# A change to a kernel

A Trainium2 kernel in raw Bass. Each change is traced through the code before it is run; then its result is given, and at the end why.

## The inputs

From the reference program:

~~~python
D_MODEL = 1024
BATCH = 1
SEQ = 1024
DEPTH = 1
DEC_BATCH = 8
DEC_SEQ = 4
PAST_LEN = 1024
PAGE_SIZE = 128
HEAD_DIM = 64
NSA_HEADS = 8
FOX_HEADS = 8
MIX_WIDTH = (NSA_HEADS + FOX_HEADS) * HEAD_DIM
NSA_KV_HEADS = 2
NSA_GROUP = NSA_HEADS // NSA_KV_HEADS
CMP_BLOCK = 32
CMP_STRIDE = 16
CMP_HIDDEN = 2 * HEAD_DIM
SLC_BLOCK = 64
N_SELECT = 16
WINDOW = 512
T5_BUCKETS = 32
T5_EXACT = T5_BUCKETS // 2
T5_MAX_DIST = 128
D_FF = -(-8 * D_MODEL // (3 * 256)) * 256
Q_BLOCK = 128
NORM_EPS = 1e-6
NEG_INF = -1e30
FORCE_SCORE = 1e4
FORGET_BIAS_INIT = 3.0
IN_SIZES = (NSA_HEADS * HEAD_DIM,) + (NSA_KV_HEADS * HEAD_DIM,) * 6 + (3 * NSA_HEADS,) + (FOX_HEADS * HEAD_DIM,) * 3 + (FOX_HEADS,)
IN_COLS = sum(IN_SIZES)
kernel_name = 'nsa_fox_hybrid_step'
_drawn_inputs = setup_inputs
def setup_inputs(seed: int = 0) -> dict:
    key = jax.random.key(seed)
    ks = jax.random.split(key, 32)
    def nrm(k, shape, scale=1.0):
        return scale * jax.random.normal(k, shape, jnp.float32)
    def gain(k, shape):
        return 1.0 + nrm(k, shape, 0.05)
    n_pages = PAST_LEN // PAGE_SIZE
    n_pool = (5 * DEC_BATCH * n_pages) // 4
    n_win = min(WINDOW, PAST_LEN)
    page_table = jax.random.permutation(ks[6], n_pool)[: DEC_BATCH * n_pages].reshape(DEC_BATCH, n_pages).astype(jnp.int32)
    return {
        'x_prompt': nrm(ks[0], (BATCH, SEQ, D_MODEL)),
        'x_sample': nrm(ks[1], (DEC_BATCH, DEC_SEQ, D_MODEL)),
        'cache_nsa_kv': nrm(ks[2], (DEPTH, n_pool, PAGE_SIZE, 4, NSA_KV_HEADS, HEAD_DIM)),
        'cache_fox_kv': nrm(ks[3], (DEPTH, n_pool, PAGE_SIZE, 2, FOX_HEADS, HEAD_DIM)),
        'cache_fox_logf': jax.nn.log_sigmoid(FORGET_BIAS_INIT + nrm(ks[4], (DEPTH, n_pool, PAGE_SIZE, FOX_HEADS))),
        'state_win_kv': nrm(ks[5], (DEPTH, DEC_BATCH, n_win, 2, NSA_KV_HEADS, HEAD_DIM)),
        'page_table': page_table,
        'rel_bias': nrm(ks[7], (T5_BUCKETS, NSA_HEADS), 0.5),
        'norm_mix_pre': gain(ks[8], (DEPTH, D_MODEL)),
        'norm_mix_post': gain(ks[9], (DEPTH, D_MODEL)),
        'norm_ffn_pre': gain(ks[10], (DEPTH, D_MODEL)),
        'norm_ffn_post': gain(ks[11], (DEPTH, D_MODEL)),
        'w_in': nrm(ks[12], (DEPTH, D_MODEL, IN_COLS), D_MODEL ** -0.5),
        'b_gate': nrm(ks[13], (DEPTH, 3, NSA_HEADS), 0.1),
        'b_forget': FORGET_BIAS_INIT + nrm(ks[14], (DEPTH, FOX_HEADS), 0.5),
        'cmp_pe': nrm(ks[15], (DEPTH, 2, CMP_BLOCK, HEAD_DIM), 0.1),
        'cmp_w1': nrm(ks[16], (DEPTH, 2, CMP_BLOCK * HEAD_DIM, CMP_HIDDEN), (CMP_BLOCK * HEAD_DIM) ** -0.5),
        'cmp_w2': nrm(ks[17], (DEPTH, 2, CMP_HIDDEN, HEAD_DIM), CMP_HIDDEN ** -0.5),
        'grp_norm_nsa': gain(ks[18], (DEPTH, NSA_HEADS * HEAD_DIM)),
        'grp_norm_fox': gain(ks[19], (DEPTH, FOX_HEADS * HEAD_DIM)),
        'w_o': nrm(ks[20], (DEPTH, MIX_WIDTH, D_MODEL), MIX_WIDTH ** -0.5),
        'w_ffn_gate': nrm(ks[21], (DEPTH, D_MODEL, D_FF), D_MODEL ** -0.5),
        'w_ffn_up': nrm(ks[22], (DEPTH, D_MODEL, D_FF), D_MODEL ** -0.5),
        'w_ffn_down': nrm(ks[23], (DEPTH, D_FF, D_MODEL), D_FF ** -0.5),
    }
def setup_inputs(seed=0):
    import zlib
    import numpy as np
    out = dict(_drawn_inputs(seed))
    spreads = {}
    factors = {}
    for name, (base, spread) in spreads.items():
        noise = np.random.default_rng([zlib.crc32(name.encode()), seed]).standard_normal(out[name].shape)
        drawn = base * np.exp(spread * noise) if base else spread * noise
        out[name] = jnp.asarray(drawn.astype(out[name].dtype))
    for name, factor in factors.items():
        out[name] = (out[name] * factor).astype(out[name].dtype)
    return out
~~~

## The kernel

This version passes the check below. Parts that the changes do not touch are left out, as marked.

~~~python
import numpy as np
import concourse.bass as bass
from concourse import mybir
from contextlib import ExitStack
F32 = mybir.dt.float32
F32R = mybir.dt.float32r
I32 = mybir.dt.int32
ACT = mybir.ActivationFunctionType
ALU = mybir.AluOpType
AX = mybir.AxisListType
P = 128
D = 1024
KD = D // P
T = 1024
QT = T // P
NS, TS = 8, 4
S = NS * TS
N = T + S
NB = N // 3
DH = 64
H = 8
G, R = 2, 4
PAST = 1024
PAGE = 128
PAGES = PAST // PAGE
WIN = 512
DFF = 2816
FT = DFF // P
CB, CS = 32, 16
NC = PAST // CS - 1
# ... lines 31 to 37 left out
    def __init__(self, sem, names, rounds=1):
        self.sem, self.names, self.per = sem, list(names), len(names)
# ... lines 40 to 48 left out
    def wait(self, eng, name, i=0, back=0):
        if back and not self.slack:
            return
        eng.wait_ge(self.sem, self.at(name, i, back))
# ... lines 53 to 65 left out
        l.update(n0=n, t0=t, stored0=list(stored))
# ... lines 67 to 73 left out
PLAN, NZ, NTURN, NAT_STORED = projection_plan()
TILE = {l["name"]: l["n0"] for l in PLAN}
def program(nc, a, o, c):
# ... lines 77 to 79 left out
    with root:
        def sb(ctx, name, shape, dt=F32):
            return ctx.enter_context(nc.sbuf_tensor(name, shape, dt))
        def sem(name):
            return root.enter_context(nc.semaphore(name))
        psum = root.enter_context(nc.psum_tensor("psum", [P, 8, 512], F32))
        bank = [psum[:, i, :] for i in range(8)]
        zT = nc.dram_tensor("zT", (NZ, P, N), F32).ap()
        vw_nat = nc.dram_tensor("vw_nat", (T, P), F32).ap()
        negck = nc.dram_tensor("negck", (H, T), F32).ap()
        gfT = nc.dram_tensor("gfT", (GF, N), F32).ap()
        bias_tab = nc.dram_tensor("bias_tab", (H, P, 384), F32).ap()
        gates_dram = nc.dram_tensor("gates_dram", (3, NS, H * TS), F32).ap()
        kc_dram = nc.dram_tensor("kc_dram", (G * DH, NC), F32).ap()
        vc_dram = nc.dram_tensor("vc_dram", (NC, G * DH), F32).ap()
        x_dram = nc.dram_tensor("x_dram", (P, KD, N), F32).ap()
        x1_dram = nc.dram_tensor("x1_dram", (P, KD, N), F32).ap()
        oT_dram = nc.dram_tensor("oT_dram", (2 * H * DH, N), F32).ap()
        ident = sb(root, "ident", [P, P])
        ones = sb(root, "ones", [P, P])
        gains = sb(root, "gains", [P, 6, KD])
        eps = sb(root, "eps", [P, 1])
        gf_nat = sb(root, "gf_nat", [P, QT + 1, GF])
# ... lines 103 to 108 stand in the diff
        build_a(nc, a, o, c, env)
        build_b(nc, a, o, c, env)
        with ExitStack() as ffn:
# ... lines 112 to 123 left out
def product(nc, dst, w_hi, w_lo, x_hi, x_lo, start, stop):
    nc.tensor.matmul(dst, w_hi, x_hi, start=start, stop=False)
    nc.tensor.matmul(dst, w_hi, x_lo, start=False, stop=False)
    return nc.tensor.matmul(dst, w_lo, x_hi, start=False, stop=stop)
TURN_BANKS = (0, 1, 2, 6, 7)
EARLY = KD * N + 2 * 2 * PAGES * 2 * P
def early_tiles(nc, ctx):
    w1 = ctx.enter_context(nc.sbuf_tensor("w1", [P, 2, CB, P], F32))
# ... lines 132 to 137 left out
        src = a["cache_nsa_kv"][0, bass.ds(page_of(eng, pages, s, p), 1)].rearrange("o p a g d -> (o p) (a g d)")[:, 0:2 * P]
        eng.dma_start(chunks[:, s // 2 % 2, s % 2, p, :], src).then_inc(done, 16)
def build_a(nc, a, o, c, env):
    (y_prompt, y_sample, nsa_kv_prompt, fox_kv_prompt, logf_prompt, win_kv_prompt,
     nsa_kv_sample, fox_kv_sample, logf_sample, win_kv_sample) = o
    ident, ones, gains, gf_nat, bank = (env[k] for k in ("ident", "ones", "gains", "gf_nat", "bank"))
    eps, pages, w1, chunks = (env[k] for k in ("eps", "pages", "w1", "chunks"))
    pages_loaded, w1_loaded, chunk_loaded = (env[k] for k in ("pages_loaded", "w1_loaded", "chunk_loaded"))
    x_dram, zT, vw_nat, negck, gfT = (env[k] for k in ("x_dram", "zT", "vw_nat", "negck", "gfT"))
    sem = env["sem"]
    ctx = ExitStack()
    with ctx:
        def sb(name, shape, dt=F32):
            return ctx.enter_context(nc.sbuf_tensor(name, shape, dt))
        xT = sb("xT", [P, KD, N])
        with ExitStack() as first:
            x_nat = first.enter_context(nc.sbuf_tensor("x_nat", [P, QT, D], F32))
            xs_nat = first.enter_context(nc.sbuf_tensor("xs_nat", [S, D], F32))
# ... lines 156 to 169 left out
        x_hi = sb("x_hi", [P, KD, N], F32R)
        x_lo = sb("x_lo", [P, KD, N], F32R)
# ... lines 172 to 174 left out
        w_hi = sb("w_hi", [P, 2, KD, P], F32R)
        w_lo = sb("w_lo", [P, 2, KD, P], F32R)
# ... lines 177 to 180 left out
        ones_set = sem("ones_set")
# ... lines 182 to 187 left out
        w_split = sem("w_split")
        gf_split = sem("gf_split")
        z_done = sem("z_done")
        z_copied = sem("z_copied")
# ... lines 192 to 222 left out
                def pair(i):
                    for s in range(2):
                        n = i * 2 + (l["n0"] + s)
                        sp.wait_ge(z_copied, n + 3)
                        sp.dma_start(zT[bass.ds(n, 1)].rearrange("o p n -> p (o n)"), z_stage[:, s, :]).then_inc(zt_stored[s], 16)
                    if not l["turn"]:
                        return
                    for s in range(2):
                        m = i * 2 + (l["t0"] + s)
                        sp.wait_ge(turn_copied, m * 3 + 5)
                        done = nat_stored[s]
                        if l["name"] == "win_kv":
                            kv = s
                            sp.dma_start(win_kv_prompt[0, 0].rearrange("(t p) a g d -> p t a (g d)", p=P)[:, :, kv],
                                           nat[:, s, QT // 2:QT, :]).then_inc(done, 16)
                            sp.dma_start(win_kv_sample[0, :, WIN - TS:WIN, kv].rearrange("s t g d -> s t (g d)"),
                                           nat[0:S, s, QT, :]).then_inc(done, 16)
                            if s == 1:
                                sp.dma_start(vw_nat.rearrange("(t p) d -> p t d", p=P), nat[:, s, 0:QT, :]).then_inc(done, 16)
                        else:
                            op, os = (nsa_kv_prompt, nsa_kv_sample) if l["name"] == "nsa_kv" else (fox_kv_prompt, fox_kv_sample)
                            cols = bass.ds(i * 256 + s * P, P)
                            sp.dma_start(op[0, 0].rearrange("(t p) a g d -> p t (a g d)", p=P)[:, :, cols],
                                           nat[:, s, 0:QT, :]).then_inc(done, 16)
                            sp.dma_start(os[0].rearrange("s t a g d -> (s t) (a g d)")[:, cols],
                                           nat[0:S, s, QT, :]).then_inc(done, 16)
# ... lines 249 to 276 left out
                def pair(i):
                    for s in range(2):
                        n = i * 2 + (l["n0"] + s)
                        pool.wait_ge(w_split, n + 1)
                        pool.dma_start(w_ring[:, s], W[:, :, bass.ds(i * 256 + (l["col"] + s * P), P)]).then_inc(w_loaded[s], 16)
# ... lines 282 to 287 left out
        def _(pe):
            pe.sem_inc(z_done, 2)
            pe.wait_ge(ident_loaded, 16)
            def turn_x(t):
                rows = P if t < QT else S
                pe.wait_ge(x_loaded[t // 2], 32 if t < QT else 16)
                for b in range(2):
                    j = 2 * t + b
                    if j >= 5:
                        pe.wait_ge(x_low, j - 4)
                        pe.wait_ge(x_raw, (j - 5) // 2 + 1)
                    for q in range(4):
                        k = 4 * b + q
                        src = x_nat[:, t, k * P:(k + 1) * P] if t < QT else xs_nat[:, k * P:(k + 1) * P]
                        last = nc.tensor.transpose(bank[TURN_BANKS[j % 5]][:, q * P:q * P + rows], src, ident[0:rows, 0:rows])
                    last.then_inc(xt_turned, 1)
            def gates(b):
                tok = slice(b * NB, (b + 1) * NB)
# ... lines 306 to 311 left out
            def spread_rstd():
                pe.wait_ge(ones_set, 5)
                pe.wait_ge(inverted, 2)
                pe.wait_ge(x_raw, QT + 1)
                pe.wait_ge(x_low, 2 * QT + 2)
                for t in range(QT + 1):
                    n = P if t < QT else S
                    if t == QT:
                        pe.wait_ge(rstd_ready, 1)
# ... lines 321 to 348 stand in the diff
                        n = i * 2 + (l["n0"] + s)
                        m = i * 2 + (l["t0"] + s)
                        pe.wait_ge(z_copied, n + 3)
                        for part in range(3):
                            pe.wait_ge(turn_copied, m * 3 + (part + 1))
                            for q in range(4 if part < 2 else 1):
                                t = 4 * part + q
                                cols = P if part < 2 else S
                                dst = bank[6 + (part if s == 0 else 1 - part) % 2]
# ... lines 358 to 364 stand in the diff
                    pe.wait_ge(rstd_ready, 3)
                    for t in range(QT + 1):
                        n = P if t < QT else S
# ... lines 368 to 372 left out
        def _(act):
            def tile_of(j):
                t, b = divmod(j, 2)
                rows = P if t < QT else S
# ... lines 377 to 379 left out
            for t in range(QT + 1):
                rows = P if t < QT else S
                for b in range(2):
                    src, ks, tok = tile_of(2 * t + b)
# ... lines 384 to 392 stand in the diff
            act.wait_ge(squared, QT + 1)
            nc.scalar.activation(total[:, :], total[:, :], ACT.Sqrt, bias=eps[:, 0:1], scale=1.0 / D).then_inc(rooted, 1)
            for part in range(3):
                act.wait_ge(spread, part + 1)
                n = 4 * P if part < 2 else S
                nc.scalar.copy(rstd[:, part * 4 * P:part * 4 * P + n], bank[6 + part % 2][:, 0:n]).then_inc(rstd_ready, 1)
# ... lines 399 to 408 left out
            for l in PLAN:
# ... lines 410 to 419 left out
                def pair(i):
                    for s in range(2):
                        m = i * 2 + (l["t0"] + s)
                        act.wait_ge(nat_stored[s], i * l["per"][s] + l["stored0"][s])
                        for part in range(3):
                            act.wait_ge(turned, m * 3 + (part + 1))
                            src = bank[6 + (part if s == 0 else 1 - part) % 2]
                            if part < 2:
                                nc.scalar.copy(nat[:, s, 4 * part:4 * part + 4, :],
                                               src[:, :].rearrange("p (q n) -> p q n", q=4)).then_inc(turn_copied, 1)
                            else:
                                nc.scalar.copy(nat[0:S, s, QT, :], src[0:S, 0:P]).then_inc(turn_copied, 1)
                loop(act, l["pairs"], pair)
# ... lines 433 to 438 stand in the diff
                ks, tok = slice(4 * b, 4 * b + 4), slice(t * P, t * P + rows)
                src = bank[TURN_BANKS[j % 5]].rearrange("p (q n) -> p q n", q=4)[:, :, 0:rows]
# ... lines 441 to 446 left out
                nc.vector.tensor_tensor(x_lo[:, ks, tok], src, x_hi[:, ks, tok].bitcast(F32), ALU.subtract).then_inc(x_low, 1)
            def split(n, s, load):
                dve.wait_ge(w_loaded[s], load)
                dve.wait_ge(z_done, n + 1)
                nc.vector.tensor_tensor(w_ring[:, s], w_ring[:, s], by_k.to_broadcast([P, KD, P]), ALU.mult).then_inc(w_high, 1)
                dve.wait_ge(w_high, n * 2 + 1)
                nc.vector.tensor_copy(w_hi[:, s], w_ring[:, s]).then_inc(w_high, 1)
                dve.wait_ge(w_high, n * 2 + 2)
                nc.vector.tensor_tensor(w_lo[:, s], w_ring[:, s], w_hi[:, s].bitcast(F32), ALU.subtract).then_inc(w_split, 1)
# ... lines 456 to 463 left out
            dve.wait_ge(gf_split, 2)
# ... lines 465 to 471 stand in the diff
                low(j)
# ... lines 473 to 480 left out
            for b in range(3):
                tok = slice(b * NB, (b + 1) * NB)
                nc.vector.tensor_tensor(gfz[:, tok], bank[3 + b][0:GF, 0:NB], rstd[0:GF, tok], ALU.mult).then_inc(gf_dve, 1)
# ... lines 484 to 497 left out
                def pair(i, ahead=True):
                    for s in range(2):
                        n = i * 2 + (l["n0"] + s)
                        dve.wait_ge(z_done, n + 3)
                        dve.wait_ge(zt_stored[s], i * 16 + 16 * (l["n0"] // 2 + 1))
                        for b in range(3):
                            tok = slice(b * NB, (b + 1) * NB)
                            last = nc.vector.scalar_tensor_tensor(out=z_stage[:, s, tok], in0=bank[3 * s + b][:, 0:NB], scalar=scale, in1=rstd[:, tok],
                                                                  op0=ALU.mult, op1=ALU.mult)
                        last.then_inc(z_copied, 1)
                        if ahead:
                            split(n + 2, s, i * 16 + 16 * (l["n0"] // 2 + 2))
# ... lines 510 to 518 left out
def loop(eng, count, body):
    if count == 1:
        body(0)
        return
    with eng.Fori(0, count) as i:
        body(i)
SEQ4 = 4
RN = NS // SEQ4
NEW = SEQ4 * TS
L = PAST + TS
LN = PAST + NEW
# ... lines 530 to 539 left out
        for c, (of, _, n) in enumerate(CT_TILES):
# ... lines 541 to 569 left out
        self.bank, self.before = {}, {}
# ... lines 571 to 641 left out
FILLS = [(kind, r, n) for r in range(RN) for kind in "KV" for n in range(PAGES)]
def build_b(nc, a, o, c, env):
    (y_prompt, y_sample, nsa_kv_prompt, fox_kv_prompt, logf_prompt, win_kv_prompt,
     nsa_kv_sample, fox_kv_sample, logf_sample, win_kv_sample) = o
    ident, psum, sem, pages, w1, chunks = (env[k] for k in ("ident", "psum", "sem", "pages", "w1", "chunks"))
    pages_loaded, w1_loaded, chunk_loaded = (env[k] for k in ("pages_loaded", "w1_loaded", "chunk_loaded"))
    zT, gfT, oT_dram, bias_tab, kc_dram, vc_dram, gates_dram = (env[k] for k in ("zT", "gfT", "oT_dram", "bias_tab", "kc_dram", "vc_dram", "gates_dram"))
    ctx = ExitStack()
    with ctx:
        def sb(name, shape, dt=F32, where=None):
            return (where or ctx).enter_context(nc.sbuf_tensor(name, shape, dt))
        with ExitStack() as early:
# ... lines 654 to 677 stand in the diff
        lfT = sb("lfT", [32, L])
        ck = sb("ck", [32, L])
        q_nsa = sb("sq_nsa", [P, NS, 32])
        q_fox = sb("sq_fox", [P, NS, 160])
        k_new = sb("k_new", [P, 6, S])
        v_new = sb("v_new", [NEW, RN, 2 * P + 512])
        gates = sb("gates", [P, RN, 3])
        s_cmp = sb("s_cmp", [P, NC])
        p_imp = sb("p_imp", [P, NC])
        impT = sb("impT", [NC, P])
        stat = sb("stat", [P, 16])
        choice = sb("choice", [P, 4, 16])
        iota = sb("iota", [P, 16])
        bias_s = sb("bias_s", [P, P + TS])
        bias_c = sb("bias_c", [P, NC])
        mask_new = sb("mask_new", [P, TS + 2 * NEW])
        bias_new = sb("bias_new", [P, NEW])
        overlap = sb("overlap", [NC, 16])
        group_sum = sb("group_sum", [P, P])
        neg_pick = sb("neg_pick", [32, SEQ4, 32])
        imp_rows = sb("imp_rows", [P, 16])
        o_nsa = sb("so_nsa", [P, P])
        o_nsaT = sb("so_nsaT", [P, P])
        B = Banks(B_JOBS)
        PE = Steps(sem("b_pe"), pe_steps())
        ACTS = Steps(sem("b_act"), act_steps())
        DVE = Steps(sem("b_dve"), dve_steps())
        ENG = {"A": ACTS, "V": DVE}
        rel_loaded, tab_done, tab_copied, tab_stored = sem("b_rel_loaded"), sem("b_tab_done"), sem("b_tab_copied"), sem("b_tab_stored")
        w2_loaded, cleared = sem("b_w2_loaded"), sem("b_cleared")
        setup_loaded, bias_c_set = sem("b_setup_loaded"), sem("b_bias_c_set")
        nsa_loaded = [sem(f"b_nsa_loaded{n}") for n in range(2)]
        lf_loaded, win_loaded, new_loaded, v_new_loaded = sem("b_lf_loaded"), sem("b_win_loaded"), sem("b_new_loaded"), sem("b_v_new_loaded")
        ring_loaded = [sem(f"b_ring_loaded{n}") for n in range(SLOTS)]
        so_stored = sem("b_so_stored")
        def ring_wait(eng, kind, r, n):
            f = FILLS.index((kind, r, n))
            eng.wait_ge(ring_loaded[f % SLOTS], 64 * (f // SLOTS + 1))
            return f % SLOTS
        with nc.Block() as block:
            @block.sync
            def _(sp):
                def load_chunks(c):
                    if c >= 2:
                        PE.wait(sp, ("ct", c - 2, 1, 3))
                    if c == 4:
                        sp.dma_start(chunks[:, 0, 0], nsa_kv_prompt[0, 0].rearrange("(t p) a g d -> p t (a g d)", p=P)[:, :, 0:2 * P]).then_inc(chunk_loaded[0], 16)
                        return
                    for b in range(2):
                        load_sequence(sp, a, pages, chunks, 2 * c + b, chunk_loaded[c % 2])
                def load_lf(r):
                    for p in range(PAGES):
                        for q in range(SEQ4):
                            page = page_of(sp, pages, r * SEQ4 + q, p)
                            sp.dma_start(lf_rows[:, r, p, q, :], a["cache_fox_logf"][0, bass.ds(page, 1)].rearrange("o p h -> (o p) h")).then_inc(lf_loaded, 16)
                def fill(f):
                    which, r, p = FILLS[f]
                    if f >= SLOTS:
                        kind, r0, p0 = FILLS[f - SLOTS]
                        PE.wait(sp, ("kf", r0, p0, SEQ4 - 1) if kind == "K" else ("use_v", r0, p0))
                    at = 0 if which == "K" else 512
                    for q in range(SEQ4):
                        page = page_of(sp, pages, r * SEQ4 + q, p)
                        src = a["cache_fox_kv"][0, bass.ds(page, 1)].rearrange("o p a h d -> (o p) (a h d)")
# ... lines 742 to 753 stand in the diff
                    if r:
                        PE.wait(pool, ("o_nsa", r - 1))
                    for q in range(SEQ4):
                        pool.dma_start(win_rows[:, :, q, :], a["state_win_kv"][0, r * SEQ4 + q].rearrange("(t p) a g d -> p t (a g d)", p=P)).then_inc(win_loaded, 16)
                    for p in range(PAGES):
                        for q in range(SEQ4):
                            page = page_of(pool, pages, r * SEQ4 + q, p)
                            pool.dma_start(nsa_page[:, p, q, :], a["cache_nsa_kv"][0, bass.ds(page, 1)].rearrange("o p a g d -> (o p) (a g d)")[:, 2 * P:4 * P]).then_inc(nsa_loaded[p // 4], 16)
# ... lines 762 to 830 left out
            def _(pe):
# ... lines 832 to 840 left out
                def position_bias():
                    pe.wait_ge(rel_loaded, 32)
                    pe.wait_ge(cleared, 4)
                    nc.tensor.matmul(psum[0:H, 7, 0:384], rel[:, :], onehot[:, :], start=True, stop=True).then_inc(tab_done, 1)
                    pe.wait_ge(tab_copied, 1)
                    pe.wait_ge(w1_loaded, 64)
# ... lines 847 to 857 stand in the diff
                    for t, count in tiles:
                        pe.wait_ge(chunk_loaded[t % 2], CT_LOADED[t])
                        for kv in range(2):
# ... lines 861 to 870 left out
                        wait_ev(("ct", tiles[-1][0], 1, 2 * tiles[-1][1] - back))
                    for kv in range(2):
                        dst = [bank_of(("hid", st, kv, g)) for g in range(G)]
                        for t in range(CB):
                            first = t // CS
                            for g in range(G):
                                part = slice(g * DH, (g + 1) * DH)
# ... lines 878 to 935 left out
                def nsa_values(r):
# ... lines 937 to 940 left out
                    pe.wait_ge(v_new_loaded, 16 * V_NEW_LOADS)
# ... lines 942 to 948 left out
                    for q in range(SEQ4):
                        nc.tensor.matmul(dst[rows_of(q), 0:P], ptT[0:NC, r, PT["cmp"], rows_of(q)], vc[:, r * SEQ4 + q, :], start=False, stop=False)
                    nc.tensor.matmul(dst[:, 0:P], ptT[0:NEW, r, PT["win"] + 4, :], v_new[:, r, P:2 * P], start=False, stop=False)
                    last = nc.tensor.matmul(dst[:, 0:P], ptT[0:NEW, r, PT["slc"] + 8, :], v_new[:, r, 0:P], start=False, stop=True)
                    PE.done(last, job)
                def keys(r):
                    pe.wait_ge(lf_loaded, 512 * (r + 1))
                    for half in range(2):
                        job = ("lf", r, half)
                        dst = bank_of(job)
                        for k in range(4):
                            last = nc.tensor.transpose(dst[0:32, k * P:(k + 1) * P], lf_rows[:, r, 4 * half + k].rearrange("p q h -> p (q h)"), ident[:, :])
# ... lines 961 to 968 left out
                    pe.wait_ge(win_loaded, 64 * (r + 1))
# ... lines 970 to 1104 left out
            def _(act):
                def turn_done(job):
                    _, r, _ = job
                    PE.wait(act, job)
                    src = psum[:, B.bank[job], :]
# ... lines 1110 to 1121 left out
                for st in range(2):
                    for job, engine, _ in compress_jobs():
                        if engine == "A" and job[0] == "ct" and CT_TILES[job[1]][0] == st:
                            evict_ct(act, nc.scalar.copy, ACTS, job)
                    for kv in range(2):
# ... lines 1127 to 1133 stand in the diff
                            ACTS.done(nc.scalar.activation(hidden[:, kv, g, 0:n], psum[:, B.bank[job], 0:n], ACT.Gelu_apprx_tanh, bias=pe_bias[:, kv:kv + 1]), ("ev", job))
                for r in range(RN):
# ... lines 1136 to 1162 left out
            def _(dve):
# ... lines 1164 to 1178 left out
                for st in range(2):
                    for job, engine, _ in compress_jobs():
                        if engine == "V" and job[0] == "ct" and CT_TILES[job[1]][0] == st:
                            evict_ct(dve, nc.vector.tensor_copy, DVE, job)
                            if job[1:] == (0, 1, 3):
# ... lines 1184 to 1191 stand in the diff
                    for s in SETS[st]:
                        DVE.done(nc.vector.tensor_copy(vc[:, s, :], bank(("vc", s))[0:NC, 0:P]), ("ev", ("vc", s)))
                dve.wait_ge(setup_loaded, 16 * SETUP_LOADS)
                dve.wait_ge(new_loaded, 16 * NEW_LOADS)
# ... lines 1196 to 1237 left out
                    DVE.done(nc.vector.tensor_copy(s_slc[:, 0:512], psum[:, B.bank["s_slc", r, 0], :]), ("ev", ("s_slc", r, 0)))
# ... lines 1239 to 1253 left out
                    DVE.done(nc.vector.tensor_reduce(stat[:, 13:14], choice[:, 1, 0:14], AX.X, ALU.max), ("last", r))
# ... lines 1255 to 1269 left out
                            DVE.done(nc.vector.tensor_copy(s_fox[:, 0:512], psum[:, B.bank["s_fox", r, 0], :]), ("ev", ("s_fox", r, 0)))
                        if n == 5:
                            DVE.done(nc.vector.tensor_copy(o_nsa[:, :], bank(("o_nsa", r))[:, 0:P]), ("ev", ("o_nsa", r)))
# ... lines 1273 to 1276 left out
                    DVE.done(nc.vector.tensor_copy(s_fox[:, 512:1024], psum[:, B.bank["s_fox", r, 1], :]), ("ev", ("s_fox", r, 1)))
# ... lines 1278 to 1290 left out
    for hp in range(PAIRS):
# ... lines 1292 to 1316 left out
    for u, (hp, m, kind, e) in enumerate(UNITS):
# ... lines 1318 to 1327 left out
    hp, m = divmod(macro, QT)
# ... lines 1329 to 1335 left out
    for hp, m, kind, e in UNITS:
# ... lines 1337 to 1370 left out
def pool_order():
    names = [("table", 0), ("table", 1), ("mask", 0, 0), ("mask", 0, 1)]
    for macro in range(MACROS):
        hp, m = divmod(macro, QT)
        if macro + 1 < MACROS:
            names += [("mask", macro + 1, e) for e in range(2)]
        if m == 2 and hp + 1 < PAIRS:
# ... lines 1378 to 1383 stand in the diff
    return dict(q_fox=sb("q_fox", [P, 2, 2, T]), k_fox=sb("k_fox", [P, 2, 2, T]), v_fox=sb("v_fox", [P, 2, 2, QT, DH]),
                decay=sb("decay", [P, 2, 2, T]), bias=sb("bias", [P, H, 2 * P]), causal=sb("causal", [P, P]), band=sb("band", [P, P]))
def build_c(nc, a, o, c, env, mixT, low):
    (y_prompt, y_sample, nsa_kv_prompt, fox_kv_prompt, logf_prompt, win_kv_prompt,
     nsa_kv_sample, fox_kv_sample, logf_sample, win_kv_sample) = o
    ident, gf_nat, psum = (env[k] for k in ("ident", "gf_nat", "psum"))
# ... lines 1390 to 1395 stand in the diff
        def sb(name, shape, dt=F32):
# ... lines 1397 to 1414 stand in the diff
        neg_max_c = sb("neg_max_c", [P, 2, 8])
# ... lines 1416 to 1418 left out
        slots = [psum[:, 2 * b:2 * b + 2, :].rearrange("p b n -> p (b n)") for b in range(2)]
# ... lines 1420 to 1427 stand in the diff
        turned, copied = sem("c_turned"), {"A": sem("c_copied_act"), "V": sem("c_copied_dve")}
# ... lines 1429 to 1450 left out
        with nc.Block() as block:
            @block.sync
            def _(sp):
# ... lines 1454 to 1464 stand in the diff
                        sp.dma_start(decay[:, hp % 2, e, :], negck[h:h + 1, :].to_broadcast([P, T])).then_inc(fox_loaded[hp % 2], 16)
                        for half in range(2):
                            part = slice(half * DH, (half + 1) * DH)
                            sp.dma_start(q_fox[part, hp % 2, e, :], rows[h * DH + TILE["q_f"] * P:(h + 1) * DH + TILE["q_f"] * P, 0:T]).then_inc(fox_loaded[hp % 2], 16)
                            sp.dma_start(k_fox[part, hp % 2, e, :], rows[h * DH + TILE["fox_kv"] * P:(h + 1) * DH + TILE["fox_kv"] * P, 0:T]).then_inc(fox_loaded[hp % 2], 16)
                        sp.dma_start(v_fox[:, hp % 2, e], fox_kv_prompt[0, 0, :, 1, h, :].rearrange("(t p) d -> p t d", p=P)).then_inc(fox_loaded[hp % 2], 16)
                for half in range(2):
# ... lines 1472 to 1491 stand in the diff
            def _(pe):
                pe.wait_ge(filled, 2)
                def scores(u):
# ... lines 1495 to 1498 left out
                    if kind == "cmp":
                        if e == 0:
                            pe.wait_ge(q_loaded[hp % 2], 64 * (hp // 2 + 1) + (64 if hp % 2 == 0 else 0))
                        for j in range(4):
                            for par in range(2):
                                i = QT - 1 - 2 * j - par
                                part = slice(par * DH, (par + 1) * DH)
# ... lines 1506 to 1775 left out
    def __init__(self, env, prefix, n, banks, sums=True):
        s = env["sem"]
        self.nc, self.env, self.n, self.banks = env["nc"], env, n, banks
# ... lines 1779 to 1782 left out
    def act(self, act, src, ready, sq, rstd, free=None):
# ... lines 1784 to 1817 left out
            last = nc.tensor.matmul(self.env["psum"][:, self.banks + b, 0:NB], self.env["ones"][:, :], ssum[:, b * NB:(b + 1) * NB],
                                    start=True, stop=True)
        last.then_inc(self.total, 1)
def build_d(nc, a, env, xT, m_hi, m_lo):
    x_dram, x1_dram, gains, psum, sem = (env[k] for k in ("x_dram", "x1_dram", "gains", "psum", "sem"))
    ctx = ExitStack()
    with ctx:
        def sb(name, shape, dt=F32):
            return ctx.enter_context(nc.sbuf_tensor(name, shape, dt))
# ... lines 1827 to 1832 left out
        w_hi = sb("d_w_hi", [P, 2, KD, P], F32R)
        w_lo = sb("d_w_lo", [P, 2, KD, P], F32R)
# ... lines 1835 to 1837 left out
        w_high, w_split = sem("d_w_high"), sem("d_w_split")
# ... lines 1839 to 1975 left out
    x1_dram, gains, psum, sem, ident = (env[k] for k in ("x1_dram", "gains", "psum", "sem", "ident"))
    y_prompt, y_sample = o[0], o[1]
    ctx = ExitStack()
    with ctx:
        def sb(name, shape, dt=F32):
            return ctx.enter_context(nc.sbuf_tensor(name, shape, dt))
# ... lines 1982 to 2034 left out
def build_e(nc, a, env, hf_hi, hf_lo, yT):
    psum, sem = env["psum"], env["sem"]
    ctx = ExitStack()
    with ctx:
        hT = ctx.enter_context(nc.sbuf_tensor("hT", [P, FT, N], F32))
        with ExitStack() as one:
            def sb(name, shape, dt=F32):
                return one.enter_context(nc.sbuf_tensor(name, shape, dt))
# ... lines 2043 to 2109 left out
            def sb(name, shape, dt=F32):
                return two.enter_context(nc.sbuf_tensor(name, shape, dt))
# ... lines 2112 to 2239 left out
~~~

## The check

Each version is built for the chip and then run in the instruction-level simulator with its race detector on. The run must end, and the outputs must be finite and agree with the reference within bounds. A version can fail by a data race, a semaphore race, a deadlock, NaN or inf, wrong values, a read of memory that it has not written, or a refusal by the build. The simulator fills memory that was never written with NaN and refuses most reads of bytes that still belong to an earlier tile. The race detector takes semaphore waits and drains, with what follows from them, as order. Queue order serves between TensorE's matmuls and transposes, except in the row-tile case below; on another engine it does not order a compute instruction's write after an earlier compute instruction's read, whatever the distance. It also counts as data races, when nothing orders them, two engines on one PSUM bank and 32-partition quadrant, reads included; two matmuls from different row tiles of one tiling mode into one bank and quadrant; and two Pool instructions in which different Q7 cores both read or both write the same 16 partitions, the cores being counted from each operand's start partition. A wait on an engine's compute instruction covers its earlier compute instructions. Most reads of SBUF or PSUM bytes last written under another tensor's name are refused, padding included.

## Change 1, to the kernel above

~~~diff
--- before.py
+++ after.py
@@ -103,6 +103,10 @@
         pages = sb(root, "pages", [1, NS * PAGES], I32)
         with ExitStack() as early:
             w1, chunks = early_tiles(nc, early)
+        with ExitStack() as early:
+            q_nsa, k_slc, k_win, v_slc, v_win = query_tiles(nc, early)
+        q_loaded = [sem(f"c_q_loaded{hp}") for hp in range(2)]
+        kv_loaded = sem("c_kv_loaded")
         pages_loaded, w1_loaded = sem("pages_loaded"), sem("w1_loaded")
         chunk_loaded = [sem(f"chunk_loaded{n}") for n in range(2)]
         env = dict(locals())
@@ -321,28 +325,27 @@
                     last = nc.tensor.matmul(bank[6 + t // 4 % 2][:, t % 4 * P:t % 4 * P + n], ones[0:n, :], diag[0:n, t, 0:n], start=True, stop=True)
                     if t % 4 == 3 or t == QT:
                         last.then_inc(spread, 1)
-            for t in range(4):
+            for t in range(5):
                 turn_x(t)
             gates(0)
-            for t in range(4, 7):
+            for t in range(5, QT + 1):
                 turn_x(t)
             gates(1)
-            for t in range(7, QT + 1):
-                turn_x(t)
             gates(2)
-            spread_rstd()
             for l in PLAN:
+                def project(i, s):
+                    n = i * 2 + (l["n0"] + s)
+                    pe.wait_ge(w_split, n + 3)
+                    pe.wait_ge(z_copied, n + 1)
+                    for b in range(3):
+                        for k in range(KD):
+                            tok = slice(b * NB, (b + 1) * NB)
+                            last = product(nc, bank[3 * s + b][:, 0:NB], w_hi[:, s, k, :], w_lo[:, s, k, :],
+                                           x_hi[:, k, tok], x_lo[:, k, tok], k == 0, k == KD - 1)
+                    last.then_inc(z_done, 1)
                 def pair(i):
                     for s in range(2):
-                        n = i * 2 + (l["n0"] + s)
-                        pe.wait_ge(w_split, n + 3)
-                        pe.wait_ge(z_copied, n + 1)
-                        for b in range(3):
-                            for k in range(KD):
-                                tok = slice(b * NB, (b + 1) * NB)
-                                last = product(nc, bank[3 * s + b][:, 0:NB], w_hi[:, s, k, :], w_lo[:, s, k, :],
-                                               x_hi[:, k, tok], x_lo[:, k, tok], k == 0, k == KD - 1)
-                        last.then_inc(z_done, 1)
+                        project(i, s)
                     if not l["turn"]:
                         return
                     for s in range(2):
@@ -358,7 +361,13 @@
                                 last = nc.tensor.transpose(dst[0:cols, q * P:(q + 1) * P],
                                                            z_stage[:, s, t * P:t * P + cols], ident[:, :])
                             last.then_inc(turned, 1)
-                loop(pe, l["pairs"], pair)
+                if l is PLAN[0]:
+                    project(0, 0)
+                    spread_rstd()
+                    project(0, 1)
+                    pair(1)
+                else:
+                    loop(pe, l["pairs"], pair)
                 if l is PLAN[0]:
                     pe.wait_ge(gf_act, 4)
                     pe.wait_ge(gf_dve, 8)
@@ -384,9 +393,10 @@
                     nc.scalar.copy(x_hi[:, ks, tok], src).then_inc(x_high, 1)
                     if b == 0:
                         nc.scalar.copy(xT[:, ks, tok], src).then_inc(x_raw, 1)
-                if t == 0:
-                    act.wait_ge(ones_set, 5)
-                else:
+            act.wait_ge(ones_set, 5)
+            for t in range(QT + 1):
+                rows = P if t < QT else S
+                if t:
                     act.wait_ge(squared, t)
                 nc.scalar.activation(square[0:rows, :], x_nat[:, t, :] if t < QT else xs_nat[:, :], ACT.Square,
                                      accum_out=total[0:rows, t:t + 1]).then_inc(squared, 1)
@@ -433,6 +443,7 @@
         @block.vector
         def _(dve):
             by_k = gains[:, 0, :].unsqueeze(2)
+            dve.sem_inc(w_split, 2)
             def low(j):
                 t, b = divmod(j, 2)
                 rows = P if t < QT else S
@@ -465,7 +476,6 @@
             nc.vector.tensor_tensor(w_gf_lo[:, :, :], w_gf[:, :, :], w_gf_hi[:, :, :].bitcast(F32), ALU.subtract).then_inc(gf_split, 1)
             for j in range(4, 14):
                 low(j)
-            dve.sem_inc(w_split, 2)
             dve.sem_inc(z_copied, 1)
             split(0, 0, 16)
             for j in range(14, 2 * QT + 2):
@@ -654,24 +664,25 @@
             sb("early_space", [P, EARLY], where=early)
             chunksT = sb("chunksT", [P, 2, CS, 5, DH], where=early)
             hidden = sb("hidden", [P, 2, G, 5 * NC], where=early)
+        kT_fox = sb("kT_fox", [P, 12, 512])
+        s_win, s_slc = sb("s_win", [P, WIN + NEW]), sb("s_slc", [P, LN])
+        sb("w1_after", [P, KD * N - 12 * 512 - WIN - NEW - LN])
         fox_ring = sb("fox_ring", [P, SLOTS, SEQ4, 512])
-        kT_fox = sb("kT_fox", [P, 12, 512])
         ptT = sb("ptT", [P, RN, 24, P])
-        s_win, s_slc, s_fox = sb("s_win", [P, WIN + NEW]), sb("s_slc", [P, LN]), sb("s_fox", [P, LN])
+        s_fox = sb("s_fox", [P, LN])
         o_fox = sb("so_fox", [P, 512])
         o_foxT = sb("so_foxT", [P, 512])
+        nsa_page = sb("nsa_page", [P, PAGES, SEQ4, 2 * P])
+        win_rows = sb("win_rows", [P, WIN // P, SEQ4, 2 * P])
         w2k = sb("w2k", [P, 3 * DH])
         w2v = sb("w2v", [P, DH])
         pe_cols = sb("pe_cols", [DH, 2, CB])
-        pe_row = sb("pe_row", [1, 2 * P])
         pe_bias = sb("pe_bias", [P, 2])
         rel = sb("rel", [33, H])
         onehot = sb("onehot", [33, 384])
         bias_vec = sb("bias_vec", [H, 384])
         kc = sb("kc", [P, 9 * NC])
         vc = sb("vc", [NC, 9, P])
-        nsa_page = sb("nsa_page", [P, PAGES, SEQ4, 2 * P])
-        win_rows = sb("win_rows", [P, WIN // P, SEQ4, 2 * P])
         lf_rows = sb("lf_rows", [P, RN, PAGES, SEQ4, H])
         kT_nsa = sb("kT_nsa", [P, 3, 512])
         lf_new = sb("lf_new", [32, RN, TS])
@@ -742,12 +753,18 @@
                         sp.dma_start(fox_ring[:, f % SLOTS, q, :], src[:, at:at + 512]).then_inc(ring_loaded[f % SLOTS], 16)
                 for chunk_tile in (2, 3, 4):
                     load_chunks(chunk_tile)
-                    if chunk_tile > 2:
-                        load_lf(chunk_tile - 3)
+                load_lf(0)
+                PE.wait(sp, ("ct", 4, 1, 1))
+                for f in range(4):
+                    fill(f)
+                load_lf(1)
                 PE.wait(sp, ("vc", 8))
                 DVE.wait(sp, ("ev", ("vc", 8)))
-                for f in range(len(FILLS)):
+                for f in range(4, len(FILLS)):
                     fill(f)
+                PE.wait(sp, ("o_nsa", RN - 1))
+                load_queries(sp, env, 0)
+                load_shared(sp, env, nsa_kv_prompt)
             @block.gpsimd
             def _(pool):
                 def load_nsa(r):
@@ -847,11 +864,7 @@
                     pe.wait_ge(w2_loaded, 64)
                     for kv in range(2):
                         for t in range(CB):
-                            last = nc.tensor.matmul(psum[0:1, 7, kv * P:(kv + 1) * P], pe_cols[:, kv, t:t + 1], w1[0:DH, kv, t, :], start=(t == 0), stop=(t == CB - 1))
-                    last.then_inc(tab_done, 1)
-                    pe.wait_ge(tab_copied, 2)
-                    for kv in range(2):
-                        last = nc.tensor.transpose(psum[:, 7, kv:kv + 1], pe_row[0:1, kv * P:(kv + 1) * P], ident[0:1, 0:1])
+                            last = nc.tensor.matmul(psum[:, 7, kv:kv + 1], w1[0:DH, kv, t, :], pe_cols[:, kv, t:t + 1], start=(t == 0), stop=(t == CB - 1))
                     last.then_inc(tab_done, 1)
                 def compress(st):
                     tiles = [(t, count) for t, (of, _, count) in enumerate(CT_TILES) if of == st]
@@ -1127,7 +1140,7 @@
                         for g in range(G):
                             job = ("hid", st, kv, g)
                             n = len(SETS[st]) * NC
-                            act.wait_ge(tab_copied, 3)
+                            act.wait_ge(tab_copied, 2)
                             PE.wait(act, job)
                             if st:
                                 PE.wait(act, ("vc", 3))
@@ -1184,8 +1197,6 @@
                                 dve.wait_ge(tab_done, 1)
                                 nc.vector.tensor_copy(bias_vec[:, :], psum[0:H, 7, 0:384]).then_inc(tab_copied, 1)
                                 dve.wait_ge(tab_done, 2)
-                                nc.vector.tensor_copy(pe_row[:, :], psum[0:1, 7, 0:2 * P]).then_inc(tab_copied, 1)
-                                dve.wait_ge(tab_done, 3)
                                 nc.vector.tensor_copy(pe_bias[:, :], psum[:, 7, 0:2]).then_inc(tab_copied, 1)
                     n, first = len(SETS[st]) * NC, SETS[st][0] * NC
                     DVE.done(nc.vector.tensor_copy(kc[:, first:first + n], bank(("kc", st))[:, 0:n]), ("ev", ("kc", st)))
@@ -1378,6 +1389,29 @@
             names += [("table", 2 * hp + 2 + e) for e in range(2)]
         names += [("factor", macro), ("sum", macro, 0), ("sum", macro, 1)]
     return names
+C_FIRST = H * 120 + 2 * 2 * 4 * DH + 2 * 2 * 4 * P
+C_QUERY = 2 * 2 * T + 2 * G * T + 2 * G * QT * DH
+def query_tiles(nc, ctx):
+    def sb(name, shape):
+        return ctx.enter_context(nc.sbuf_tensor(name, shape, F32))
+    sb("behind_mix", [P, 3 * KD * N + C_FIRST])
+    return sb("q_nsa", [P, 2, 2, T]), sb("k_slc", [P, G, T]), sb("k_win", [P, G, T]), sb("v_slc", [P, G, QT, DH]), sb("v_win", [P, G, QT, DH])
+def load_queries(sp, env, hp):
+    rows = env["zT"].rearrange("n p t -> (n p) t")
+    for e in range(2):
+        src = rows[(2 * hp + e) * DH + TILE["q_n"] * P:(2 * hp + e + 1) * DH + TILE["q_n"] * P, 0:T]
+        for half in range(2):
+            sp.dma_start(env["q_nsa"][half * DH:(half + 1) * DH, hp % 2, e, :], src).then_inc(env["q_loaded"][hp % 2], 16)
+def load_shared(sp, env, nsa_kv_prompt):
+    rows = env["zT"].rearrange("n p t -> (n p) t")
+    done = env["kv_loaded"]
+    for half in range(2):
+        part = slice(half * DH, (half + 1) * DH)
+        sp.dma_start(env["k_slc"][part, :, :], rows[(TILE["nsa_kv"] + 2) * P:(TILE["nsa_kv"] + 3) * P, 0:T].rearrange("(g d) t -> d g t", g=G)).then_inc(done, 16)
+        sp.dma_start(env["k_win"][part, :, :], rows[TILE["win_kv"] * P:(TILE["win_kv"] + 1) * P, 0:T].rearrange("(g d) t -> d g t", g=G)).then_inc(done, 16)
+    for g in range(G):
+        sp.dma_start(env["v_slc"][:, g], nsa_kv_prompt[0, 0, :, 3, g, :].rearrange("(t p) d -> p t d", p=P)).then_inc(done, 16)
+        sp.dma_start(env["v_win"][:, g], env["vw_nat"].rearrange("(t p) (g d) -> p t g d", p=P, g=G)[:, :, g, :]).then_inc(done, 16)
 def low_tiles(nc, ctx):
     def sb(name, shape, dt=F32):
         return ctx.enter_context(nc.sbuf_tensor(name, shape, dt))
@@ -1390,6 +1424,7 @@
     zT, vw_nat, negck, oT_dram, bias_tab, kc_dram, vc_dram = (env[k] for k in ("zT", "vw_nat", "negck", "oT_dram", "bias_tab", "kc_dram", "vc_dram"))
     sem = env["sem"]
     rows = zT.rearrange("n p t -> (n p) t")
+    q_nsa, k_slc, k_win, v_slc, v_win, q_loaded, kv_loaded = (env[k] for k in ("q_nsa", "k_slc", "k_win", "v_slc", "v_win", "q_loaded", "kv_loaded"))
     q_fox, k_fox, v_fox, decay, bias, causal, band = (low[k] for k in ("q_fox", "k_fox", "v_fox", "decay", "bias", "causal", "band"))
     ctx = ExitStack()
     with ctx:
@@ -1397,18 +1432,14 @@
             return ctx.enter_context(nc.sbuf_tensor(name, shape, dt))
         bias_cmp = sb("bias_cmp", [P, H, 120])
         bias_cx = sb("bias_cx", [P, 2, 2, 4, DH])
-        q_nsa = sb("q_nsa", [P, 2, 2, T])
-        k_slc = sb("k_slc", [P, G, T])
-        k_win = sb("k_win", [P, G, T])
+        outT = sb("outT", [P, 2, 4, P])
+        weighed = sb("weighed", [P, 2, 4, P])
+        sb("c_query", [P, C_QUERY])
         k_cmp = sb("k_cmp", [P, G, DH])
-        v_slc = sb("v_slc", [P, G, QT, DH])
-        v_win = sb("v_win", [P, G, QT, DH])
         v_cmp = sb("v_cmp", [P, 2, G * DH])
         probs = sb("probs", [P, 4, T])
         probsT = sb("probsT", [P, 4, T])
         cmpT = sb("cmpT", [P, 2, 2, 512])
-        outT = sb("outT", [P, 2, 4, P])
-        weighed = sb("weighed", [P, 2, 4, P])
         o_sum = sb("o_sum", [P, 2, P])
         parts = sb("parts", [P, 4, 4])
         neg_max = sb("neg_max", [P, 4])
@@ -1420,8 +1451,6 @@
         ring = [psum[:, 4 + b, :] for b in range(3)]
         outs = psum[:, 7, :]
         tables_loaded, filled = sem("c_tables_loaded"), sem("c_filled")
-        kv_loaded = sem("c_kv_loaded")
-        q_loaded = [sem(f"c_q_loaded{hp}") for hp in range(2)]
         fox_loaded = [sem(f"c_fox_loaded{hp}") for hp in range(2)]
         sampled_loaded = sem("c_sampled_loaded")
         scored, part_done, max_done, exp_done = sem("c_scored"), sem("c_part_done"), sem("c_max_done"), sem("c_exp_done")
@@ -1454,11 +1483,6 @@
                 flat = bias_tab.rearrange("h q x -> h (q x)")[:, 127:127 + P * 383].rearrange("h (q x) -> q h x", x=383)
                 sp.dma_start(bias[:, :, :], flat[:, :, 0:2 * P]).then_inc(tables_loaded, 16)
                 sp.wait_ge(filled, 2)
-                def load_q(hp):
-                    for e in range(2):
-                        src = rows[(2 * hp + e) * DH + TILE["q_n"] * P:(2 * hp + e + 1) * DH + TILE["q_n"] * P, 0:T]
-                        for half in range(2):
-                            sp.dma_start(q_nsa[half * DH:(half + 1) * DH, hp % 2, e, :], src).then_inc(q_loaded[hp % 2], 16)
                 def load_fox(hp):
                     for e in range(2):
                         h = 2 * hp + e
@@ -1472,20 +1496,12 @@
                     part = slice(half * DH, (half + 1) * DH)
                     sp.dma_start(k_cmp[part, :, 0:NC], kc_dram.rearrange("(g d) n -> d g n", g=G)).then_inc(q_loaded[0], 16)
                     sp.dma_start(v_cmp[half * DH:half * DH + NC, half, :], vc_dram).then_inc(q_loaded[0], 16)
-                load_q(0)
-                for half in range(2):
-                    part = slice(half * DH, (half + 1) * DH)
-                    sp.dma_start(k_slc[part, :, :], rows[(TILE["nsa_kv"] + 2) * P:(TILE["nsa_kv"] + 3) * P, 0:T].rearrange("(g d) t -> d g t", g=G)).then_inc(kv_loaded, 16)
-                    sp.dma_start(k_win[part, :, :], rows[TILE["win_kv"] * P:(TILE["win_kv"] + 1) * P, 0:T].rearrange("(g d) t -> d g t", g=G)).then_inc(kv_loaded, 16)
                 load_fox(0)
-                for g in range(G):
-                    sp.dma_start(v_slc[:, g], nsa_kv_prompt[0, 0, :, 3, g, :].rearrange("(t p) d -> p t d", p=P)).then_inc(kv_loaded, 16)
-                    sp.dma_start(v_win[:, g], vw_nat.rearrange("(t p) (g d) -> p t g d", p=P, g=G)[:, :, g, :]).then_inc(kv_loaded, 16)
                 sp.dma_start(mixT[:, :, T:N], oT_dram.rearrange("(k p) n -> p k n", p=P)[:, :, T:N]).then_inc(sampled_loaded, 16)
                 for hp in range(1, PAIRS):
                     if hp >= 2:
                         sp.wait_ge(summed, summed_through(last_pair((hp - 1) * QT - 1)))
-                    load_q(hp)
+                    load_queries(sp, env, hp)
                     load_fox(hp)
                 sp.wait_ge(sampled_loaded, 16)
             @block.tensor
~~~

### Trace

1. Hunks in order.
 - Root: `query_tiles` places `q_nsa, k_slc, k_win, v_slc, v_win` in a stack that is closed at once; `q_loaded` and `kv_loaded` move to root.
 - A, PE: turns regrouped 5 + 4. `spread_rstd` moves between `project(0, 0)` and `project(0, 1)` (banks 0-2, 6-7, 3-5).
 - A, ACT: the `Square` loop follows all copies.
 - A, DVE: `sem_inc(w_split, 2)` moves to the front.
 - B, tiles: `kT_fox, s_win, s_slc` move to the front, `w1_after` is added, `nsa_page, win_rows` move up, `pe_row` goes.
 - B, SP: four early fills, `load_lf(1)` later, query loads at the end.
 - B, PE/ACT/DVE: `pe_bias` straight from matmul; `tab_done` and `tab_copied` count to 2.

2. PE turns. `turn_x(4)` has j = 8, 9 and waits `x_low` >= 4 and 5. Can DVE reach low(4) before `gates(0)` runs? `low(4)` follows the `gf_split` wait, which DVE's own split instructions meet; low(j) needs ACT's copy of turn j. At j = 17, `x_low` >= 13 concerns low(12), ahead of `split(0, 0, 16)`. No printed wait in that stretch depends on a gate product, so there is no cycle.

3. `project(0, 0)` writes banks 0, 1, 2. Turns j = 15, 16, 17 use `TURN_BANKS[0..2]`, the same banks. Its own waits are `w_split` >= 3 and `z_copied` >= 1, both met before low(14). The waits `x_low` >= 18 and `x_raw` >= 9 now come later, in `spread_rstd`. Does anything earlier hold PE? `gates(2)` covers tokens 704..1055, so it reads `x_lo` of tile 8. In the old order it preceded `spread_rstd` and had to have `x_low` 18 itself; its wait lines are left out. low(17) follows ACT's x_high copy of j = 17, issued after the x_raw copy of j = 16, so all readers of those banks are finished. This rests on the reads `gates(2)` must make.

4. Spread and project(0, 1). `w_split` >= 4 needs split n = 1, which needs `z_done` >= 2, given by `pe.sem_inc(z_done, 2)`. `z_copied` >= 2 protects banks 3-5 until the `gfz` multiply, which needs `rstd`, hence spread. Spread comes first in PE order. DVE's z copy of n = 0 waits `z_done` >= 3, supplied by project(0, 0). No cycle.

5. `pair(1)` alone replaces the loop. It needs two pairs and no turn in PLAN[0], or the turns of pair 0 would be missing. The plan is left out; 512 query columns make four tiles, two pairs, without a cache turn. Consistent, but unseen.

6. ACT. `ones_set` 5 is still waited before the first `accum_out`; `squared` >= t chains the writes of `square`. x_nat is loaded because ACT has passed every turn. `z_stage` is written after `rstd`, itself after `squared` >= 9.

7. `w_split` += 2 at the front lets Pool's `w_split` >= 1 and >= 2 pass at once. The first `w_ring` loads then start before low(13). Does w_ring share bytes with x_nat? Its allocation is left out. If it did, this would be a data race; no printed line shows it.

8. B map in floats from the root end, with KD * N = 8448. Front: 6144 + 528 + 1040 + 736 = 8448. w1 is 8192 there, chunks 8192 at 8448 if the hidden pad agrees with EARLY = 16640. chunksT ends at 26880, hidden at 28140. The old w2k stood at 15920 + 2048·SLOTS and had to clear 28140, so SLOTS is at least 6; 7 would break the space sum below. With 6: fox_ring 8448..20736, ptT to 26880, s_fox, o_fox and o_foxT to 28944, nsa_page to 37136, win_rows to 41232, then w2k. Tiles live during compression stay above 28140.

9. kT_fox, s_win and s_slc now lie on w1. Their writers evict PSUM after later PE jobs; the last w1 readers are the `hid` matmuls, earlier in PE order. A wait on the later job covers them.

10. Early fills 0..3 cover 8448..16640, exactly chunks. `PE.wait(sp, ("ct", 4, 1, 1))` is the last transpose of the last chunk tile (one sequence, pieces 0 and 1). All chunk loads were awaited by PE. Fills from 4 on keep the `vc` waits. `load_lf(1)` is needed only by `keys(1)`, after compression, so SP and PE do not cross.

11. Query loads. 3·8448 + 960 + 1024 + 2048 = 29376, plus 10240 = 39616: inside nsa_page and win_rows. `PE.wait(sp, ("o_nsa", RN - 1))` is the same event that frees these tiles for Pool's next round, so readers are done. In C, bias_cmp, bias_cx, outT and weighed add 4032, matching C_FIRST, provided C starts at 25344; that allocation is hidden, though m_hi, m_lo and one more tile give this number. Bytes are written and read under the same names.

12. Counts: `q_loaded[0]` gets 64 in B and 64 in C, against a wait of 128. `kv_loaded` gets eight loads, 128, as before. `rows` remains for load_fox.

13. `pe_bias`: w1 slice [64, 128] against pe_cols [64, 1] gives [128, 1], the former row already transposed. The second group's start clears bits, not column 0's data; the Trainium skill's PSUM page says so. DVE waits `tab_done` 2, ACT `tab_copied` 2. No printed line still wants 3.

14. Space in B. To w2k: 164928 bytes. w2k through vc 11268, lf_rows/kT_nsa/lf_new 8224, lfT/ck 8224, sq_nsa through gates 13080, the rest 4564: 210288. Root adds 2628 if the left-out GF is 32: 212916, against 212992 if 208 KiB is usable. It fits by 76 bytes; padding to 32 bytes would add about 140. The skill calls the limit approximate and gives no padding for this allocator. Removing pe_row (1024 bytes) is what brings it under, which suggests a fit.

15. Weighing: the riskiest new access is `project(0, 0)` into banks 0-2, closed by the `x_low` that gates(2) must have. Remaining doubts are space, then w_ring's place. No printed line shows a failure, so the forecast is a pass.

Verdict before the run: it passes the check (chance of passing: 73 in 100).

### Result

The version was refused by the build.

~~~text
AssertionError: ran out of SBUF while allocating tensor neg_pick (dt.float32[32, 4, 32]); need 512B, have 224B (base=229120, top=229344)
  line 2224, in kernel: program(nc, a, o, c)
  line 114, in program: build_b(nc, a, o, c, env)
  line 708, in build_b: neg_pick = sb("neg_pick", [32, SEQ4, 32])
  line 662, in sb: return (where or ctx).enter_context(nc.sbuf_tensor(name, shape, dt))
~~~

## Trying a fix

Allocation in build_b stops at `neg_pick`: it needs 512 bytes and 224 remain between base 229120 and top 229344. `imp_rows`, `o_nsa` and `o_nsaT` would take 1088 more, so the overrun is 288 + 1088 = 1376 bytes. The line that sets it off is `sb("w1_after", ...)`: 8448 - 6144 - 528 - 1040 = 736 floats, 2944 bytes held by no live tile, against 1024 saved by `pe_row`. Step 14 judged that this fits. A repair must recover at least 1376 bytes yet keep `fox_ring` behind `w1`, since fills 0 to 3 start before compression ends. `o_fox` needs 2048 bytes and fits the gap. By step 8's map its old place, floats 27184 to 27696, lay on `hidden`, so its writes already had to follow the last compression matmuls.

~~~diff
--- before.py
+++ after.py
@@ -667,9 +667,9 @@
         kT_fox = sb("kT_fox", [P, 12, 512])
         s_win, s_slc = sb("s_win", [P, WIN + NEW]), sb("s_slc", [P, LN])
-        sb("w1_after", [P, KD * N - 12 * 512 - WIN - NEW - LN])
+        o_fox = sb("so_fox", [P, 512])
+        sb("w1_after", [P, KD * N - 12 * 512 - WIN - NEW - LN - 512])
         fox_ring = sb("fox_ring", [P, SLOTS, SEQ4, 512])
         ptT = sb("ptT", [P, RN, 24, P])
         s_fox = sb("s_fox", [P, LN])
-        o_fox = sb("so_fox", [P, 512])
         o_foxT = sb("so_foxT", [P, 512])
         nsa_page = sb("nsa_page", [P, PAGES, SEQ4, 2 * P])
~~~

The tiles of B should now end 2048 bytes lower, 672 bytes under the top. `fox_ring` keeps its start. `nsa_page` and `win_rows` move down to floats 28432 to 40720, still above the end of `hidden` at 28140 and still covering the query tiles at 29376 to 39616. The new overlap of `o_fox` with `w1` is safe if its first write follows compression, as the old layout required. The refusal hid every run-time fault, and the earlier `w_ring` loads remain the main doubt. Chance of passing: 73 in 100.

The patched version failed with a semaphore race.

~~~text
SemaphoreRace: SP (I-3843) increments semaphore 158:b_lf_loaded from 512 to 528 and is not ordered after PE (I-7761)'s wait for it >= 512, which can be met by SP (I-3170) (incremented it to 16), SP (I-3184) (incremented it to 32), SP (I-3198) (incremented it to 48), SP (I-3212) (incremented it to 64), SP (I-3226) (incremented it to 80), SP (I-3240) (incremented it to 96), SP (I-3254) (incremented it to 112), SP (I-3268) (incremented it to 128), SP (I-3282) (incremented it to 144), SP (I-3296) (incremented it to 160), SP (I-3310) (incremented it to 176), SP (I-3324) (incremented it to 192), SP (I-3338) (incremented it to 208), SP (I-3352) (incremented it to 224), SP (I-3366) (incremented it to 240), SP (I-3380) (incremented it to 256), SP (I-3394) (incremented it to 272), SP (I-3408) (incremented it to 288), SP (I-3422) (incremented it to 304), SP (I-3436) (incremented it to 320), SP (I-3450) (incremented it to 336), SP (I-3464) (incremented it to 352), SP (I-3478) (incremented it to 368), SP (I-3492) (incremented it to 384), SP (I-3506) (incremented it to 400), SP (I-3520) (increment
~~~

### A second try, on top of the first

The first fault is gone: the build now passes, and a fault that it hid shows, from the change and not from the first patch. The message, cut at its end, concerns `lf_loaded`. `load_lf(0)` starts 8 · 4 = 32 loads of 16, which make 512, the count that `keys(0)` awaits on PE. The first load of `load_lf(1)` raises it from 512 to 528. The change sets this call behind the wait for `("ct", 4, 1, 1)` and four fills. None of these orders it after PE's wait, which comes after compression, or after the completion of the first 32 loads. Either order would do. Waiting for `keys(0)` would hold the loads back until then, so SP should await 512 just before `load_lf(1)`. Every later increment then follows those that PE counted.

~~~diff
--- before.py
+++ after.py
@@ -758,4 +758,5 @@
                 for f in range(4):
                     fill(f)
+                sp.wait_ge(lf_loaded, 512)
                 load_lf(1)
                 PE.wait(sp, ("vc", 8))
~~~

At SP's new wait only the 32 loads of `load_lf(0)` have been issued, so 512 needs all of them and depends on no engine: no deadlock. The next 512 follow both that wait and the increments that PE counts, and `keys(1)` takes all 1024. Refills of the ring already follow their PE readers, and `q_loaded[0]` is awaited at its full 128. Space is unchanged. What remains is a later fault in the query loads or section C that this stop hid. Chance of passing: 80 in 100.

The patched version passed the check.

The run confirms that the added wait clears the semaphore race and that the layout fits; the patched version was not run on a chip. The patch cures the fault. It gives up the overlap of the two `load_lf` batches, and fills from 4 on queue behind that wait. That PE's wait "comes after compression" rests on left-out lines, and so does the first patch's condition that `o_fox` is first written after the last reads of `w1`.

## Why change 1 failed

Two rules decide. The first is the allocator's limit, which the message gives: everything allocated together must end no higher than the top. The starting kernel did so by 544 bytes, and the change's net growth of 1920 exceeded that.

The second is that one count cannot tell which of two batches of loads has landed: the Trainium skill's DMA page warns of this for loads in flight that share a semaphore. A later increment is safe if it follows the wait, or the increments that it counts. The starting kernel passed, but the printed lines do not show why its two batches raised no race.

On a chip. The build refuses this version, so no program exists and nothing reaches a chip.

The trace in hindsight. Step 14 went wrong. It reached 212916 against 212992, "fits by 76 bytes", noted that "padding to 32 bytes would add about 140", and still read this as a fit. Adding the 140 gives 213056, already over that limit. The Trainium skill's SBUF page says only about 208 KiB, so a margin of 76 bytes proved nothing. The step also said that removing `pe_row` "is what brings it under", without netting its bytes against those of `w1_after`.

The step's sum without the last four tiles is 211316, while the message has 229120. The gap of 17804 is likely the 16384-byte descriptor scratch counted in the base, the 140 of padding and 1280 that the printed lines do not place.

Step 10 missed the second fault. It asked whether moving `load_lf(1)` could make SP and PE wait on each other, but not whether its increments could satisfy the wait of `keys(0)`. Step 12 checked the totals of other semaphores, and a total does not show that order. The patched version passed, so the doubts about `w_ring` and the query loads brought no failure in the check.

To carry over. When a change adds a filler tile to fix offsets in a kernel near its SBUF limit, net the bytes added against the bytes removed, and pad each tile before comparing with the limit. A margin smaller than the unresolved padding is not a fit. When a batch of loads moves, check also that its increments cannot fill a wait meant for an earlier batch on the same semaphore.
